# A change to a kernel

A Trainium2 kernel in raw Bass. Each change is traced through the code before it is run; then its result is given, and at the end why.

## The inputs

From the reference program:

~~~python
D_MODEL = 1024
BATCH = 1
SEQ = 512
DEPTH = 1
HEAD_DIM = 64
NSA_HEADS = 8
NSA_KV_GROUPS = 2
FOX_HEADS = 8
ROT_DIM = HEAD_DIM // 4
ROPE_THETA = 500000.0
CMP_BLOCK = 32
CMP_STRIDE = 16
SEL_BLOCK = 64
N_SEL = 8
WINDOW = 512
Q_BLOCK = 128
N_EXPERTS = 32
TOP_K = 4
D_FF = D_MODEL
SWIGLU_ALPHA = 1.702
SWIGLU_LIMIT = 7.0
MOE_BLOCK = 128
NORM_EPS = 1e-6
NEG = -1e30
FORCE_BONUS = 1e4
NSA_Q = NSA_HEADS * HEAD_DIM
NSA_KV = NSA_KV_GROUPS * HEAD_DIM
NSA_GATE = NSA_HEADS * 3
FOX_W = FOX_HEADS * HEAD_DIM
IN_SIZES = [NSA_Q, NSA_KV, NSA_KV, NSA_KV, NSA_KV, NSA_KV, NSA_KV, NSA_GATE, FOX_W, FOX_W, FOX_W, FOX_HEADS, D_MODEL, D_MODEL]
IN_COLS = sum(IN_SIZES)
IN_SPLITS = [int(v) for v in np.cumsum(IN_SIZES)[:-1]]
kernel_name = 'hybrid_nsa_fox_moe_block'
_drawn_inputs = setup_inputs
def setup_inputs(seed: int = 0) -> dict:
    key = jax.random.key(seed)
    ks = jax.random.split(key, 20)
    L, D, E, F = DEPTH, D_MODEL, N_EXPERTS, D_FF
    nrm = lambda k, shape: jax.random.normal(k, shape, jnp.float32)
    return {
        'x': nrm(ks[0], (BATCH, SEQ, D)),
        'positions': jax.random.randint(ks[1], (BATCH, 1), 0, 1024, jnp.int32) + jnp.arange(SEQ, dtype=jnp.int32)[None, :],
        'norm1_g': 1.0 + 0.02 * nrm(ks[2], (L, D)),
        'w_in': nrm(ks[3], (L, D, IN_COLS)) * D ** -0.5,
        'cmp_pos_emb': 0.1 * nrm(ks[4], (L, 2, CMP_BLOCK, HEAD_DIM)),
        'cmp_w1': nrm(ks[5], (L, 2, CMP_BLOCK * HEAD_DIM, HEAD_DIM)) * (CMP_BLOCK * HEAD_DIM) ** -0.5,
        'cmp_w2': nrm(ks[6], (L, 2, HEAD_DIM, HEAD_DIM)) * HEAD_DIM ** -0.5,
        'fox_f_bias': 2.0 + 0.5 * nrm(ks[7], (L, FOX_HEADS)),
        'w_proj_nsa': nrm(ks[8], (L, NSA_Q, D)) * NSA_Q ** -0.5,
        'w_proj_fox': nrm(ks[9], (L, FOX_W, D)) * FOX_W ** -0.5,
        'w_out': nrm(ks[10], (L, D, D)) * D ** -0.5,
        'norm2_g': 1.0 + 0.02 * nrm(ks[11], (L, D)),
        'router_w': nrm(ks[12], (L, D, E)) * D ** -0.5,
        'router_b': 0.01 * nrm(ks[13], (L, E)),
        'expert_w1': nrm(ks[14], (L, E, D, 2 * F)) * D ** -0.5,
        'expert_b1': 0.01 * nrm(ks[15], (L, E, 2 * F)),
        'expert_w2': nrm(ks[16], (L, E, F, D)) * F ** -0.5,
        'expert_b2': 0.01 * nrm(ks[17], (L, E, D)),
        'norm_f_g': 1.0 + 0.02 * nrm(ks[18], (D,)),
    }
def setup_inputs(seed=0):
    import zlib
    import numpy as np
    out = dict(_drawn_inputs(seed))
    spreads = {}
    factors = {'expert_b1': 8.0, 'expert_b2': 8.0, 'norm_f_g': 2.908}
    for name, (base, spread) in spreads.items():
        noise = np.random.default_rng([zlib.crc32(name.encode()), seed]).standard_normal(out[name].shape)
        drawn = base * np.exp(spread * noise) if base else spread * noise
        out[name] = __import__('jax').numpy.asarray(drawn.astype(out[name].dtype))
    for name, factor in factors.items():
        out[name] = (out[name] * factor).astype(out[name].dtype)
    return out
~~~

## The kernel

This version passes the check below. Parts that the changes do not touch are left out, as marked.

~~~python
from contextlib import ExitStack
import numpy as np
import concourse.bass as bass
from concourse import mybir
F32 = mybir.dt.float32
BF16 = mybir.dt.bfloat16
F16 = mybir.dt.float16
I32 = mybir.dt.int32
ALU = mybir.AluOpType
ACT = mybir.ActivationFunctionType
AX = mybir.AxisListType
P = 128
S = 512
D = 1024
NT = S // P
NK = D // P
DH = 64
NH = 8
G = 2
HPG = NH // G
CB, CS = 32, 16
NC = (S - CB) // CS + 1
ROT = DH // 4
# ... lines 24 to 39 left out
SCALE = DH ** -0.5
ALPHA, LIMIT = 1.702, 7.0
SIZES = [NH * DH] + [G * DH] * 6 + [NH * 3] + [NH * DH] * 3 + [NH, D, D]
# ... lines 43 to 45 left out
N_VW = P + NH * 3 + NH
NCP = 32
# ... lines 48 to 57 left out
class Steps:
    def __init__(self, eng, sem):
        self.eng, self.sem, self.n, self.turn = eng, sem, 0, 0
    def link(self, ins):
        ins.then_inc(self.sem, 1)
        self.n += 1
        self.eng.wait_ge(self.sem, self.turn + self.n)
    def enter(self, i, per):
        self.turn, self.first, self.per = i * per, self.n, per
    def leave(self, turns):
# ... lines 68 to 78 stand in the diff
GATES_PRE = NK - PAIRS
class Fills:
    def __init__(self, start, names, i=0):
        self.bank = dict(names)
        self.at = {}
        self.per = {W0: 0, W1: 0}
# ... lines 85 to 88 left out
    def __call__(self, name):
        b = self.bank[name]
        return b, self.at[name] + self.i * self.per[b]
class PreFills:
    def __call__(self, name):
        n = PRE.index(name)
        return n % BANKS, n // BANKS
def later(start, names, turns):
    return {b: start[b] + turns * sum(bank == b for _, bank in names) for b in (W0, W1)}
N_NSA = {b: sum(n % BANKS == b for n in range(len(PRE))) for b in (W0, W1)}
N_NSA_LAST = later(N_NSA, NSA_BODY, PAIRS - 1)
# ... lines 100 to 106 stand in the diff
                 expert_b2, norm_f_g, rope_freqs, out):
    with ExitStack() as ctx:
        def sb(name, shape, dt=F32):
            return ctx.enter_context(nc.sbuf_tensor(name, shape, dt))
# ... lines 111 to 117 left out
        ring = sb("ring", [P, 12, 2048])
# ... lines 119 to 132 left out
        w_c1 = staged(o2, 2, 16, DH)
        w_c2 = staged(o2 + 2 * 16 * DH, 2, DH)
        pos_c = staged(o2 + 2 * 16 * DH + 2 * DH, 2, 16)
        w_fox = staged(0, 3, NK, P)
        xs = sb("xs", [P, NT, D])
        hT = sb("hT", [P, NK, S])
        mixT = sb("mixT", [P, NK, S])
# ... lines 140 to 143 left out
        xn = mix_f.rearrange("p (t d) -> p t d", t=NT)
        oT_nsa = sb("oT_nsa", [P, PAIRS, S])
        oT_fox = sb("oT_fox", [P, PAIRS, S])
        kT_sel_all = sb("kT_sel", [P, G, S])
# ... lines 148 to 153 stand in the diff
        q_plain, q_rope, q_fox, k_fox = (qk[:, n, :] for n in range(4))
        decay_lo, decay_hi = qk[:, 0:2, :].rearrange("p a s -> p (a s)"), mix_f[:, 2 * P_LEN:]
        def decay_of(h, t):
            w = P * (t + 1)
# ... lines 158 to 162 left out
        v_fox = sb("v_fox", [P, NT, P])
        rope_pT = sb("rope_pT", [P, 2 * S + 2 * P_LEN])
        rope_cos, rope_sin = (rope_pT[:, S * n:S * n + S] for n in range(2))
        pT_f = rope_pT[:, 2 * S:]
        pT = pT_f.rearrange("p (a b) -> p a b", a=2)
        kv_c = pT_f[:, 0:4 * S].rearrange("p (k g s) -> p k g s", k=2, g=G)
        pcT = sb("pcT", [P, S])
        pc = sb("pc", [P, NT, 2, NCP])
        mask = sb("mask", [P, S])
# ... lines 172 to 178 stand in the diff
        g1 = sb("g1", [P, NK])
        f_bias = sb("f_bias", [P, NH])
        st = sb("st", [P, 64])
        ss1, rs1, tmp1, tmp2 = st[:, 0:4], st[:, 4:8], st[:, 8:12], st[:, 12:16]
        mx, ngm, sums, wts = (st[:, 16 + 8 * k:24 + 8 * k].rearrange("p (a b) -> p a b", a=2) for k in range(4))
        cmx, csum = (st[:, 48 + 8 * k:56 + 8 * k].rearrange("p (t h) -> p t h", t=NT) for k in range(2))
        lf = sb("lf", [P, 3, NT, NH])
# ... lines 186 to 188 left out
        hid = pcT[:, 0:3 * G * NC].rearrange("p (m g c) -> p m g c", m=3, g=G)
        hbias = sb("hbias", [P, 1])
        freq = sb("freq", [P, 1])
        ang = oT_nsa[:, :, :]
        ps = ctx.enter_context(nc.psum_tensor("ps", [P, 8, 512], F32))
        o_bank = ps[:, O_BANK, :]
        def work(b):
            return ps[:, b, :]
        def scores(h, t):
            bank, at = {3: (3 * h, 0), 2: (3 * h + 1, 0), 0: (3 * h + 1, 384), 1: (SHARED, 2 * P * h)}[t]
            return ps[:, bank, at:at + P * (t + 1)]
# ... lines 200 to 213 left out
        consts = sem("consts")
# ... lines 215 to 217 left out
        pe_took, pool_took, dve_took = sem("pe_took"), sem("pool_took"), sem("dve_took")
# ... lines 219 to 223 left out
        work_full = [sem("work_full%d" % b) for b in range(BANKS)]
        work_free = [sem("work_free%d" % b) for b in range(BANKS)]
        angles = sem("angles")
        sines = sem("sines")
        raw_k_ready = sem("raw_k_ready")
        pool_rope = sem("pool_rope")
        rope_done = sem("rope_done")
# ... lines 231 to 236 left out
        q_ready = sem("q_ready")
# ... lines 238 to 314 left out
        pc_f = pc[:, :, :, :].rearrange("p t h c -> p (t h c)")
# ... lines 316 to 322 left out
        HC, HC_FIRST, FIRST_X, SLOTS_AT, SECOND_X = 0, 3, 2, 6, 7
# ... lines 324 to 341 left out
        up_now, down_now = (now_b[:, 32 * n:32 * n + w // TG].unsqueeze(2) for n, w in enumerate((UP_B, DOWN_B)))
# ... lines 343 to 353 left out
        def slabs_of(slots):
            return [slab(k, h) for k in slots for h in range(2)]
        def up_slab(rows, j):
# ... lines 357 to 362 stand in the diff
        router_loaded = sem("router_loaded")
        mix_full = sem("mix_full")
        mix_sig = sem("mix_sig")
# ... lines 366 to 432 left out
        def _(sp):
# ... lines 434 to 440 left out
            for g in range(G):
                sp.dma_start(freq[DH * g:DH * (g + 1), :], rope_freqs[:, :]).then_inc(pos_loaded, 16)
            sp.dma_start(pos_i, positions[0:1, :].partition_broadcast(P)).then_inc(pos_loaded, 16)
            for j in range(2):
                sp.dma_start(w_c1[:, j, :, :], cmp_w1[0, j].rearrange("(l p) h -> p l h", p=P)).then_inc(w_cmp_loaded, 16)
                sp.dma_start(w_c2[DH * j:DH * (j + 1), j, :], cmp_w2[0, j]).then_inc(w_cmp_loaded, 16)
                sp.dma_start(pos_c[:, j, :], cmp_pos_emb[0, j].rearrange("(l two) d -> (two d) l", two=2),
                             allow_slow_non_contiguous=True)\
                  .then_inc(w_cmp_loaded, 16)
            def load_q(i):
# ... lines 451 to 462 stand in the diff
                load_gate(c, c % 2)
# ... lines 464 to 469 stand in the diff
            with sp.Fori(0, PAIRS - 2) as i:
# ... lines 471 to 476 stand in the diff
            def load_fox(j, part):
                at = (C_FQ, C_FK, C_FV)[part]
                sp.dma_start(w_fox[:, part, :, :], w_in_v[:, :, bass.ds(at + P * j, P)])\
                  .then_inc(w_fv_loaded if part == 2 else w_fqk_loaded, 16)
            def load_decay(j):
                for h in range(2):
                    sp.dma_start(decay_k[h], decay_d[1, bass.ds(2 * j + h, 1), :].partition_broadcast(P)).then_inc(decay_rows, 16)
            for part in range(3):
                load_fox(0, part)
# ... lines 486 to 491 stand in the diff
                    b, n = fills(name)
                    sp.wait_ge(work_full[b], n + 1)
                    load_fox(j, part)
# ... lines 495 to 500 left out
            with sp.Fori(0, PAIRS - 2) as j:
# ... lines 502 to 504 left out
            b, n = Fills(N_FOX, FOX_BODY, PAIRS - 2)("fv")
            sp.wait_ge(work_full[b], n + 1)
            sp.wait_ge(decay_rows, 32 * PAIRS)
            def load_mix(c, b):
                w, s = w_mix[b], w_mix_loaded[b]
                for a in range(G):
                    src = w_proj_nsa[0].rearrange("(a i d) n -> a d i n", a=G, d=DH)[a]
                    sp.dma_start(w["pn"][a * DH:(a + 1) * DH, :, :], src[:, :, bass.ds(P * c, P)]).then_inc(s, 16)
                src = w_proj_fox[0].rearrange("(k p) n -> p k n", p=P)
                sp.dma_start(w["pf"][:, :, :], src[:, :, bass.ds(P * c, P)]).then_inc(s, 16)
            for b in range(2):
                load_mix(b, b)
            sp.wait_ge(pT_free, 3 * PAIRS + 1)
# ... lines 518 to 532 left out
            def load_pair(e, u):
                if u < NK // 2:
                    src = expert_w1[0].rearrange("e (p u c) n -> e p u (c n)", p=P, c=2)
                else:
                    src = expert_w2[0].rearrange("e (p u c) n -> e p u (c n)", p=P, c=4)
                at = u % (NK // 2)
                slot = (W1_FIRST if isinstance(e, int) and e == 0 else W1_LATER)[u] if u < NK // 2 else W2_SLOTS[at]
                src = src[bass.ds(e, 1), :, at, :] if not isinstance(e, int) else src[e:e + 1, :, at, :]
                sp.dma_start(pair_slot(slot), src.rearrange("e p n -> (e p) n")).then_inc(slabs_loaded[u], 16)
            def load_lone(c):
                src = expert_w1[0].rearrange("e (p c) n -> e p c n", p=P)[0, :, c, :]
                sp.dma_start(FIRST_SLABS[c], src).then_inc(lone_loaded[c - LONE][0], 16)
# ... lines 545 to 551 left out
            b, n = Fills(N_FOX_LAST, FOX_LAST)("gf")
            sp.wait_ge(work_full[b], n + 1)
# ... lines 554 to 586 left out
            def load_last_w2():
                for s in range(NK // 2):
                    src = expert_w2[0].rearrange("e (p s c) n -> e p s (c n)", p=P, c=2)[E - 1:E, :, s, :]
                    sp.wait_ge(w1_used, NK * (E - 1) + s // 2 * 2 + 2)
                    sp.dma_start(slab(W2_LAST[s // 2], s % 2), src.rearrange("e p n -> (e p) n")).then_inc(*last_load(s))
# ... lines 592 to 601 left out
            with sp.Fori(0, MAX_EXTRA) as o:
                with sp.If(total > o):
# ... lines 604 to 606 left out
                    sp.sem_inc(sp_took, 1)
                    for c in range(NK):
                        src = expert_w1[0].rearrange("e (p c) n -> e p c n", p=P)[bass.ds(e, 1), :, c, :]
                        sp.dma_start(ring[:, c, :], src.rearrange("e p n -> (e p) n")).then_inc(ov_w, 16)
                    for c in range(4):
                        src = expert_w2[0].rearrange("e (p s k) n -> e p s (k n)", p=P, k=2)[bass.ds(e, 1), :, c, :]
                        sp.dma_start(ring[:, NK + c, :], src.rearrange("e p n -> (e p) n")).then_inc(ov_w, 16)
                    sp.wait_ge(ov_y, 32 * o + 32)
                    sp.sem_inc(sp_took, 1)
# ... lines 616 to 624 left out
        def _(pool):
            step = Steps(pool, pool_step)
            def take(semaphore, value):
                pool.wait_ge(semaphore, value)
                pool.sem_inc(pool_took, 1)
            step.link(pool.memset(ident[:, :], 0.0))
            pool.affine_select(out=ident[:, :], in_=ident[:, :], compare_op=ALU.not_equal, fill=1.0, base=0,
                               pattern=[[-1, P]], channel_multiplier=1).then_inc(consts, 1)
            step.link(pool.memset(hbias[:, :], -0.5))
            step.link(pool.memset(mask[:, :], 0.0))
# ... lines 635 to 652 stand in the diff
            step.link(pool.memset(cmp_neg[:, :, :, :], 0.0))
            step.link(pool.memset(cmp_one[:, :, :, :], 1.0))
            for m, fill in ((cmp_neg, NEG), (cmp_one, 0.0)):
                pool.affine_select(out=m[:, :, :, :], in_=m[:, :, :, :], compare_op=ALU.is_ge, fill=fill, base=1 - CB,
                                   pattern=[[P, NT], [0, 2], [-CS, NCP]], channel_multiplier=1).then_inc(consts, 1)
            step.link(pool.memset(kT_cmp[:, :], 0.0))
            step.link(pool.memset(v_cmp[:, :], 0.0))
            pool.memset(ones8, 1.0).then_inc(consts, 1)
            def rope_part(src):
                pool.tensor_tensor(ropeT, src, rope_cos[:, :], ALU.mult).then_inc(pool_rope, 1)
            pool.wait_ge(sines, 2)
            for n, src in enumerate((q_plain, q_rope)):
                pool.wait_ge(raw_k_ready, n + 1)
                if n:
                    pool.wait_ge(rope_done, n)
                rope_part(src)
            pool.wait_ge(q_ready, 1)
            pool.wait_ge(rope_done, 2)
            rope_part(q_plain)
            def nsa(i, last):
                take(cmp_weighted, i + 1)
                pool.tensor_tensor(pc[:, :, :, :], pc[:, :, :, :], cmp_one[:, :, :, :], ALU.mult).then_inc(cmp_masked, 1)
                if not last:
                    take(rope_done, i + 3)
                    take(q_ready, i + 2)
                    rope_part(q_plain)
            with pool.Fori(0, PAIRS - 1) as i:
                nsa(i, False)
            nsa(PAIRS - 1, True)
            def decays(j):
                take(decay_rows, 32 * j + 32)
                for h in range(2):
                    for t in range(NT):
                        w, n = P * (t + 1), 2 * j + h
                        ins = pool.tensor_scalar(decay_of(h, t), decay_k[h][:, 0:w], c_query[:, t, n:n + 1], None, ALU.add)
# ... lines 688 to 693 left out
            take(rope_done, PAIRS + 2)
            take(decay_ready, 2)
            take(scores_ready, 8 * 2 * PAIRS)
            decays(0)
            for j in range(1, PAIRS):
                take(max_ready, 4 * PAIRS + 2 * j)
# ... lines 700 to 707 left out
            step.link(pool.affine_select(out=earlier, in_=earlier, compare_op=ALU.is_gt, fill=0.0, base=0,
                                         pattern=[[1, P]], channel_multiplier=-1))
            step.link(pool.iota(value[:, :, :, 0], pattern=[[-P, NT], [0, E]], base=S, channel_multiplier=-1,
# ... lines 711 to 713 left out
            step.link(pool.iota(pad_of, pattern=[[0, 1]], base=0, channel_multiplier=1,
                                allow_small_or_imprecise_dtypes=True))
            pool.iota(slot_no, pattern=[[1, CAP]], base=-int(UNPLACED), channel_multiplier=0,
# ... lines 717 to 802 left out
            pool.sem_inc(ov_over, 1)
            with pool.Fori(0, MAX_EXTRA) as o:
                with pool.If(total > o):
# ... lines 806 to 820 left out
                    pool.sem_inc(ov_over, 1)
        @block.scalar
        def _(act):
            def evacuated(fills, name, ops):
                b, n = fills(name)
                act.wait_ge(work_full[b], n + 1)
                for out_ap, at, *scale in ops:
                    src = at(work(b))
                    last = act.activation(out_ap, src, ACT.Copy, scale=scale[0] if scale else 1.0)
                last.then_inc(work_free[b], 1)
# ... lines 831 to 836 left out
            pre = PreFills()
            act.wait_ge(small_loaded, 16)
            for c in range(0, NK, 2):
                b, n = pre("hT%d" % c)
                act.wait_ge(work_full[b], n + 1)
                act.activation(hT[:, c, :], work(b), ACT.Copy, scale=g1[:, c:c + 1]).then_inc(work_free[b], 1)
            for k, name in enumerate(("kc", "vc")):
                b, n = pre(name)
                act.wait_ge(work_full[b], n + 1)
                for g in range(G):
                    src = work(b)[g * DH:(g + 1) * DH, :]
                    act.activation(kv_c[0:DH, k, g, :], src, ACT.Copy).then_inc(act_step, 1)
                    last = act.activation(kv_c[DH:P, k, g, 0:S - 1], src[:, 1:S], ACT.Copy)
                last.then_inc(work_free[b], 1)
                if k == 0:
                    act.wait_ge(angles, 1)
                    act.activation(rope_sin[:, :], ang[:, 0, :], ACT.Sin).then_inc(sines, 1)
                    act.activation(rope_cos[:, :], ang[:, 1, :], ACT.Sin).then_inc(sines, 1)
            for name, dst in (("ks", q_plain), ("kw", q_rope)):
                b, n = pre(name)
                act.wait_ge(work_full[b], n + 1)
                act.activation(dst, work(b), ACT.Copy).then_inc(work_free[b], 1)
                act.wait_ge(work_free[b], n + 1)
                act.sem_inc(raw_k_ready, 1)
            b, n = pre("vs")
            act.wait_ge(work_full[b], n + 1)
            act.activation(v_sel[:, :, :], work(b).rearrange("p (t c) -> p t c", t=NT), ACT.Copy)\
               .then_inc(work_free[b], 1)
            for k in range(2):
                b, n = pre("vw%d" % k)
                act.wait_ge(work_full[b], n + 1)
                src, tt = work(b)[:, 0:2 * N_VW].rearrange("p (t n) -> p t n", t=2), slice(2 * k, 2 * k + 2)
                act.activation(lf[:, 0, tt, :], src[:, :, N_VW - NH:], ACT.Copy).then_inc(act_step, 1)
                act.activation(v_win[:, tt, :], src[:, :, 0:P], ACT.Copy).then_inc(act_step, 1)
                act.activation(gates[:, :, tt].rearrange("p n t -> p t n"), src[:, :, P:N_VW - NH], ACT.Sigmoid)\
                   .then_inc(work_free[b], 1)
            def take_gate(fills, c, n, name):
                b, k = fills(name)
                dst = gate_raw[:, c, n, :] if isinstance(c, int) else \
                    gate_raw[:, bass.ds(c, 1), n, :].rearrange("p a s -> p (a s)")
                act.wait_ge(work_full[b], k + 1)
                act.activation(dst, work(b), ACT.Copy).then_inc(work_free[b], 1)
            def take_gates(c):
                take_gate(pre, c, 0, "gn%d" % c)
                take_gate(pre, c, 1, "gf%d" % c)
# ... lines 882 to 889 left out
            take_gates(2)
            def take_q(fills, name, dst, scale):
                b, n = fills(name)
# ... lines 893 to 898 stand in the diff
            def exps(u, h):
                act.wait_ge(max_ready, 2 * u + h + 1)
                for t in range(NT):
# ... lines 902 to 914 left out
            act.sem_inc(o_free, 1)
# ... lines 916 to 920 left out
            def take_o(to, n, values):
                act.wait_ge(pT_free, values + 1)
                act.activation(to[:, n, :] if isinstance(n, int) else
                               to[:, bass.ds(n, 1), :].rearrange("p a s -> p (a s)"), o_bank, ACT.Copy).then_inc(o_free, 1)
            def nsa(i, last):
                f = Fills(N_NSA_LAST, NSA_LAST) if last else Fills(N_NSA, NSA_BODY, i)
                act.wait_ge(cmp_shifted, i + 1)
                act.activation(pc[:, :, :, :], pc[:, :, :, :], ACT.Exp).then_inc(cmp_exp, 1)
# ... lines 929 to 931 left out
                else:
                    act.wait_ge(pool_rope, i + 3)
                    take_q(f, "q", q_plain, SCALE)
                    act.sem_inc(q_ready, 1)
                softmax(2 * i + 1)
                if last:
                    take_q(f, "fk", k_fox, 1.0)
                    act.sem_inc(fox_qk_ready, 1)
                else:
                    take_gate(f, GATES_PRE + i, 0, "gn")
                take_o(oT_nsa, i, 2 * i + 2)
                if not last:
                    take_gate(f, GATES_PRE + i, 1, "gf")
            with act.Fori(0, PAIRS - 1) as i:
                nsa(i, False)
            nsa(PAIRS - 1, True)
            def fox(j, last):
                f = Fills(N_FOX_LAST, FOX_LAST) if last else Fills(N_FOX, FOX_BODY, j)
                softmax(2 * PAIRS + j)
                if last:
                    take_gate(f, NK - 1, 0, "gn")
                else:
                    take_q(f, "fq", q_fox, SCALE)
                take_o(oT_fox, j, 2 * PAIRS + j + 1)
                if last:
                    take_gate(f, NK - 1, 1, "gf")
                else:
                    take_q(f, "fk", k_fox, 1.0)
                    act.sem_inc(fox_qk_ready, 1)
            with act.Fori(0, PAIRS - 1) as j:
# ... lines 962 to 967 left out
            for u in range(2 * NT):
                t, n = u // 2, u % 2
                half = slice(n * 512, (n + 1) * 512)
                act.wait_ge(x2_ready, u + 1)
                act.activation(junk, xs[:, t, half], ACT.Square, accum_out=ss_half[:, u:u + 1]).then_inc(squares, 1)
# ... lines 973 to 1011 left out
            act.sem_inc(ov_act, 2)
            with act.Fori(0, MAX_EXTRA) as o:
                with act.If(total > o):
# ... lines 1015 to 1021 left out
                    for n, cols in enumerate((slice(0, 512), slice(512, 768))):
# ... lines 1023 to 1037 left out
        def _(pe):
            def bank(fills, name):
                b, n = fills(name)
                if not (isinstance(n, int) and n == 0):
                    pe.wait_ge(work_free[b], n)
                return work(b), work_full[b]
            def matmuls(dst, lhs, rhs, n):
                for c in range(n):
                    last = pe.matmul(dst, lhs(c), rhs(c), start=(c == 0), stop=(c == n - 1))
                return last
            pre = PreFills()
            pe.wait_ge(consts, 1)
            for t in range(NT):
# ... lines 1051 to 1054 left out
                for c in range(NK):
                    w, full = bank(pre, "hT%d" % c)
                    last = pe.transpose(w[:, t * P:(t + 1) * P], xn[:, t, c * P:(c + 1) * P], ident[:, :])
                    if t == NT - 1:
                        last.then_inc(full, 1)
            def first_hT(c):
                pe.wait_ge(work_free[c], 1)
                return hT[:, c, :]
# ... lines 1063 to 1065 left out
            for name, at in (("kc", C_KC), ("vc", C_VC), ("ks", C_KS), ("kw", C_KW)):
                if name == "ks":
                    pe.wait_ge(w_small_loaded, 32)
                w, full = bank(pre, name)
                matmuls(w, small(at, P), first_hT if name == "kc" else lambda c: hT[:, c, :], NK).then_inc(full, 1)
            for name, src, n, tiles in (("vs", small(C_VS, P), P, range(NT)), ("vw0", small(C_VW, N_VW), N_VW, (0, 1)),
                                        ("vw1", small(C_VW, N_VW), N_VW, (2, 3))):
                w, full = bank(pre, name)
                for k, t in enumerate(tiles):
                    last = matmuls(w[:, k * n:(k + 1) * n], lambda c: hT[:, c, t * P:(t + 1) * P], src, NK)
                last.then_inc(full, 1)
            def project_gate(fills, name, b, n):
                w, full = bank(fills, name)
                matmuls(w, lambda c: w_gate[b][n][:, c, :], lambda c: hT[:, c, :], NK).then_inc(full, 1)
            def project_gates(c):
                pe.wait_ge(w_gate_loaded[c % 2], 32 * (c // 2) + 32)
# ... lines 1082 to 1095 stand in the diff
                last = pe.transpose(w[0:NH, t * P:(t + 1) * P], lf[:, 2, t, :], ident[:, :])
            last.then_inc(full, 1)
            project_gates(1)
            pe.wait_ge(w_cmp_loaded, 16 * 6)
            w, full = bank(pre, "hkv")
            n = G * NC
            for l in range(CB // 2):
                for k in range(2):
                    pe.matmul(w[DH * k:DH * (k + 1), 0:n].rearrange("p (g c) -> p g c", g=G), w_c1[:, k, l, :],
                              kv_c[:, k, :, 2 * l:2 * l + CS * (NC - 1) + 1:CS], start=(l == 0), stop=(l == CB // 2 - 1))
            for l in range(CB // 2):
                for k in range(2):
                    last = pe.matmul(w[DH * k:DH * (k + 1), n:n + 1], w_c1[:, k, l, :], pos_c[:, k, l:l + 1],
                                     start=(l == 0), stop=(l == CB // 2 - 1))
            last.then_inc(full, 1)
            w, full = bank(pre, "cq")
# ... lines 1112 to 1114 left out
            last.then_inc(full, 1)
            project_gates(2)
            w, full = bank(pre, "kcmp")
            pe.wait_ge(hid_ready, 1)
            for g in range(G):
                last = pe.matmul(w[DH * g:DH * (g + 1), NCP * g:NCP * g + NC], w_c2[0:DH, 0, :], hid[0:DH, 0, g, :],
                                 start=True, stop=True)
            last.then_inc(full, 1)
            w, full = bank(pre, "vcmp")
            for g in range(G):
                last = pe.matmul(w[NCP * g:NCP * g + NC, DH * g:DH * (g + 1)], hid[DH:P, 0, g, :], w_c2[DH:P, 1, :],
                                 start=True, stop=True)
            last.then_inc(full, 1)
            def project_q(fills, n):
                pe.wait_ge(w_q_loaded, n)
                w, full = bank(fills, "q")
# ... lines 1131 to 1138 stand in the diff
                    if (h, t) == (0, 1):
                        pe.wait_ge(scores_ready, 8 * u + 1)
                    pe.matmul(scores(h, t), q[rows, t * P:(t + 1) * P], k[rows, 0:P * (t + 1)],
                              start=True, stop=True).then_inc(scores_ready, 1)
            def turned(u):
                pe.wait_ge(normed_lo, 4 * u + 4)
                for h, k in ((0, 0), (0, 1), (0, 2), (1, 2), (1, 0), (1, 1)):
                    if h == 0 and k == 2:
                        pe.wait_ge(normed, 4 * u + 4)
                    for n, (kt, t) in enumerate(PT_FILLS[k]):
# ... lines 1149 to 1151 left out
            def valued(u, v, first, last):
                for n, kt in enumerate((0, 1, 3, 2)):
# ... lines 1154 to 1158 left out
                    for h in range(2):
                        ins = pe.matmul(o_bank[h * DH:(h + 1) * DH, kt * P:S], v[:, kt, h * DH:(h + 1) * DH],
                                        pT[:, h, at:at + S - kt * P], start=(first and n == 0), stop=(last and n == 3))
                ins.then_inc(pT_free, 1)
            for b in range(BANKS):
                pe.wait_ge(work_free[b], (len(PRE) - b + BANKS - 1) // BANKS)
            pe.sem_inc(pT_free, 1)
            pe.wait_ge(rope_done, 3)
            pe.wait_ge(cmp_ready, 2)
            def part(fills, name, w_c, first, end):
                b, _ = fills(name)
                w, full = bank(fills, name) if first == 0 else (work(b), work_full[b])
                for c in range(first, end):
                    ins = pe.matmul(w, w_c(c), hT[:, c, :], start=(c == 0), stop=(c == NK - 1))
                if end == NK:
                    ins.then_inc(full, 1)
            def part_gate(fills, name, b, n, first, end):
                part(fills, name, lambda c: w_gate[b][n][:, c, :], first, end)
            def part_q(fills, loaded, first, end):
                if first == 0:
                    pe.wait_ge(w_q_loaded, loaded)
                part(fills, "q", lambda c: w_q[:, c, :], first, end)
            def part_fox(fills, j, k, first, end):
                if first == 0 and k == 0:
                    pe.wait_ge(w_fqk_loaded, 32 * j + 32)
                part(fills, ("fq", "fk")[k], lambda c: w_fox[:, k, c, :], first, end)
            def part_fox_v(fills, j, first, end):
                if first == 0:
                    pe.wait_ge(w_fv_loaded, 16 * j + 16)
                b, _ = fills("fv")
                w, full = bank(fills, "fv") if first == 0 else (work(b), work_full[b])
                for t in range(first, end):
                    ins = matmuls(w[:, t * P:(t + 1) * P], lambda c: hT[:, c, t * P:(t + 1) * P],
                                  lambda c: w_fox[:, 2, c, :], NK)
                if end == NT:
                    ins.then_inc(full, 1)
            def nsa(i, last):
                f = Fills(N_NSA_LAST, NSA_LAST) if last else Fills(N_NSA, NSA_BODY, i)
                pe.wait_ge(rope_done, i + 3)
                w, full = bank(f, "cmp")
                for t in range(NT):
                    ins = pe.matmul(w[:, t * 2 * NCP:(t + 1) * 2 * NCP], q_plain[:, t * P:(t + 1) * P], kT_cmp[:, :],
                                    start=True, stop=True)
                ins.then_inc(full, 1)
                scored(2 * i, q_rope, kT_sel)
# ... lines 1204 to 1210 left out
                else:
                    pe.wait_ge(w_gate_loaded[0], 32 * (GATES_PRE // 2) + 32 * i + 32)
                    part_gate(f, "gn", 0, 0, 0, 2)
                pe.wait_ge(o_free, i + 1)
                valued(2 * i, v_sel, True, False)
                scored(2 * i + 1, q_rope, kT_win)
                w, full = bank(f, "pc")
                pe.sem_inc(pe_took, 1)
                pe.wait_ge(cmp_masked, i + 1)
                pe.sem_inc(pe_took, 1)
                for t in range(NT):
                    ins = pe.transpose(w[0:2 * NCP, t * P:(t + 1) * P], pc[:, t, :, :].rearrange("p h c -> p (h c)"), ident[:, :])
                ins.then_inc(full, 1)
                if last:
# ... lines 1225 to 1237 stand in the diff
                valued(2 * i + 1, v_win, False, True)
# ... lines 1239 to 1245 stand in the diff
            def fox(j, last):
                f = Fills(N_FOX_LAST, FOX_LAST) if last else Fills(N_FOX, FOX_BODY, j)
                u = 2 * PAIRS + j
                pe.wait_ge(fox_qk_ready, j + 1)
                scored(u, q_fox, k_fox)
                if last:
                    pe.wait_ge(w_gate_loaded[1], 32 * (GATES_PRE // 2) + 32)
                    part_gate(f, "gn", 1, 0, 0, NK)
# ... lines 1254 to 1256 left out
                if last:
                    part_gate(f, "gf", 1, 1, 0, 2)
                else:
                    part_fox(f, j + 1, 1, 0, 2)
                pe.wait_ge(o_free, PAIRS + j + 1)
                pe.wait_ge(fox_v_ready, j + 1)
                valued(u, v_fox, True, True)
                if last:
                    part_gate(f, "gf", 1, 1, 2, NK)
# ... lines 1266 to 1268 left out
            with pe.Fori(0, PAIRS - 1) as j:
                fox(j, False)
            fox(PAIRS - 1, True)
            for b in (W0, W1):
                pe.wait_ge(work_free[b], N_WORK[b])
            pe.wait_ge(o_free, 1 + 2 * PAIRS)
            pe.sem_inc(mix_used, 2)
            pe.sem_inc(mix_free, 2)
            with pe.Fori(0, NK // 2) as i:
                for b in range(2):
# ... lines 1279 to 1281 left out
                    matmuls(ps[:, 4 * b + 2, :], lambda c: w["pn"][:, c, :], lambda c: oT_nsa[:, c, :], PAIRS)
                    matmuls(ps[:, 4 * b + 3, :], lambda c: w["pf"][:, c, :], lambda c: oT_fox[:, c, :], PAIRS)\
# ... lines 1284 to 1302 left out
            def count_earlier(t):
                pe.wait_ge(chosen_ready, t + 1)
                def counted(to, own, first, end, tiles):
                    for s in tiles:
                        ins = pe.matmul(to[:, first:end], own if s == t else ones, chosen[:, s, first:end],
# ... lines 1308 to 1358 left out
            def turn_first_x(n=0):
                first, end = ((0, FIRST), (FIRST, CAP))[n]
                w, to = end - first, (ps[:, FIRST_X, :], ps[:, SECOND_X, 256:512])[n]
# ... lines 1362 to 1503 left out
            def second_last(b):
                pe.wait_ge(b_last_ready, 2)
                for n, w in enumerate((512, 256)):
# ... lines 1507 to 1540 left out
        def _(dve):
            step = Steps(dve, dve_step)
            def take(semaphore, value):
                dve.wait_ge(semaphore, value)
                dve.sem_inc(dve_took, 1)
            def mean_square(to, ss, eps):
                return dve.tensor_scalar(to, ss, 1.0 / D, eps, ALU.mult, ALU.add)
# ... lines 1548 to 1564 left out
            pre = PreFills()
            for c in range(1, NK, 2):
                b, n = pre("hT%d" % c)
                dve.wait_ge(work_full[b], n + 1)
                dve.tensor_scalar(hT[:, c, :], work(b), g1[:, c:c + 1], None, ALU.mult).then_inc(work_free[b], 1)
# ... lines 1570 to 1575 stand in the diff
                step.link(dve.tensor_scalar(turns_, turns_, MAGIC, -MAGIC, ALU.add, ALU.add))
                step.link(dve.scalar_tensor_tensor(ang[:, k, :], turns_, -PI1, a0, ALU.mult, ALU.add))
                step.link(dve.scalar_tensor_tensor(ang[:, k, :], turns_, -PI2, ang[:, k, :], ALU.mult, ALU.add))
                step.link(dve.scalar_tensor_tensor(ang[:, k, :], turns_, -PI3, ang[:, k, :], ALU.mult, ALU.add))
                step.link(dve.tensor_scalar(ang[:, k, :], ang[:, k, :], shift * TWO_PI, 3.1415925, ALU.add, ALU.min))
                step.link(dve.tensor_scalar(ang[:, k, :], ang[:, k, :], -3.1415925, None, ALU.max))
            dve.sem_inc(angles, 1)
            for k in range(2):
                b, n = pre("vw%d" % k)
                dve.wait_ge(work_free[b], n + 1)
            step.link(dve.tensor_tensor(lf[:, 0, :, :], lf[:, 0, :, :],
                                        f_bias[:, :].unsqueeze(1).broadcast_to([P, NT, NH]), ALU.add))
            dve.scalar_tensor_tensor(lf[:, 1, :, :], lf[:, 0, :, :], -1.0, lf[:, 0, :, :], ALU.mult, ALU.max)\
               .then_inc(arg_ready, 1)
            dve.wait_ge(func_ready, 1)
            dve.tensor_scalar(lf[:, 1, :, :], lf[:, 1, :, :], 1.0, None, ALU.add).then_inc(arg_ready, 1)
# ... lines 1592 to 1609 stand in the diff
            dve.wait_ge(work_full[b], n + 1)
            dve.tensor_tensor_scan(decay[:, 0, :], ones8, work(b)[0:NH, :], 0.0, ALU.mult, ALU.add)\
               .then_inc(work_free[b], 1)
            dve.wait_ge(work_free[b], n + 1)
            dve.tensor_scalar(decay[:, 1, :], decay[:, 0, :], -1.0, None, ALU.mult).then_inc(decay_ready, 1)
            b, n = pre("hkv")
            dve.wait_ge(work_full[b], n + 1)
            step.link(dve.tensor_copy(hbias[:, :], work(b)[:, G * NC:G * NC + 1]))
            z, t, a = (hid[:, m, :, :].rearrange("p g c -> p (g c)") for m in range(3))
            dve.tensor_scalar(z, work(b)[:, 0:G * NC], hbias[:, 0:1], None, ALU.add).then_inc(work_free[b], 1)
            dve.wait_ge(work_free[b], n + 1)
# ... lines 1621 to 1627 left out
            b, n = pre("cq")
            dve.wait_ge(work_full[b], n + 1)
            dve.tensor_copy(c_query.rearrange("p t n -> p (t n)"), work(b)[:, 0:NT * NH]).then_inc(work_free[b], 1)
            dve.wait_ge(work_free[b], n + 1)
            dve.sem_inc(decay_ready, 1)
            b, n = pre("kcmp")
            dve.wait_ge(work_full[b], n + 1)
            for g in range(G):
                rows, cols = slice(DH * g, DH * (g + 1)), slice(NCP * g, NCP * g + NC)
                last = dve.tensor_copy(kT_cmp[rows, cols], work(b)[rows, cols])
            last.then_inc(work_free[b], 1)
            b, n = pre("vcmp")
            dve.wait_ge(work_full[b], n + 1)
            for g in range(G):
                rows, cols = slice(NCP * g, NCP * g + NC), slice(DH * g, DH * (g + 1))
                last = dve.tensor_copy(v_cmp[rows, cols], work(b)[rows, cols])
# ... lines 1644 to 1650 stand in the diff
                    take(scores_ready, 8 * u + n)
                    dve.tensor_tensor_reduce(scores(h, t), scores(h, t), added(h, t), 1.0, -3e38,
                                             ALU.add, ALU.max, mx[:, h, t:t + 1]).then_inc(dve_step, 1)
                    step.n += 1
# ... lines 1655 to 1691 left out
            dve.wait_ge(consts, 5)
# ... lines 1693 to 1697 left out
            def nsa(i, last):
                f = Fills(N_NSA_LAST, NSA_LAST) if last else Fills(N_NSA, NSA_BODY, i)
                b, n = f("cmp")
                whole = csum.unsqueeze(3).broadcast_to([P, NT, 2, NCP])
                dve.wait_ge(work_full[b], n + 1)
                dve.tensor_tensor(flat(pc[:, :, :, :]), work(b)[:, 0:NT * 2 * NCP], flat(cmp_neg[:, :, :, :]), ALU.add)\
                   .then_inc(work_free[b], 1)
                dve.wait_ge(work_free[b], n + 1)
                step.link(dve.tensor_reduce(cmx, pc[:, :, :, :], AX.X, ALU.max))
                dve.tensor_tensor(pc[:, :, :, :], pc[:, :, :, :], cmx.unsqueeze(3).broadcast_to([P, NT, 2, NCP]),
# ... lines 1708 to 1710 left out
                step.link(dve.tensor_reduce(csum, pc[:, :, :, :], AX.X, ALU.add))
# ... lines 1712 to 1716 left out
                dve.tensor_tensor(pc[:, :, :, :], pc[:, :, :, :], whole, ALU.mult).then_inc(cmp_weighted, 1)
                take_pT(2 * i)
                maxima(2 * i + 1, causal)
                b, n = f("pc")
                dve.wait_ge(work_full[b], n + 1)
# ... lines 1722 to 1728 stand in the diff
            with dve.Fori(0, PAIRS - 1) as i:
                step.enter(i, DVE_NSA)
                nsa(i, False)
                step.leave(PAIRS - 1)
            nsa(PAIRS - 1, True)
            def take_v(f):
                b, n = f("fv")
                dve.wait_ge(work_full[b], n + 1)
                dve.tensor_copy(v_fox[:, :, :], work(b).rearrange("p (t c) -> p t c", t=NT)).then_inc(work_free[b], 1)
                dve.wait_ge(work_free[b], n + 1)
                dve.sem_inc(fox_v_ready, 1)
            take_v(Fills(N_NSA_LAST, NSA_LAST))
            def fox(j, last):
                u = 2 * PAIRS + j
# ... lines 1743 to 1748 left out
            with dve.Fori(0, PAIRS - 1) as j:
                step.enter(j, DVE_FOX)
                fox(j, False)
                step.leave(PAIRS - 1)
            fox(PAIRS - 1, True)
# ... lines 1754 to 1848 left out
            def take_first_x(n):
                groups = slice(*((0, FIRST // TG), (FIRST // TG, NG))[n])
                wide = [P, NK, groups.stop - groups.start, TG]
                src = (ps[:, FIRST_X, :], ps[:, SECOND_X, 256:512])[n]
# ... lines 1853 to 1968 left out
            def expert(e, b, landed):
# ... lines 1970 to 1979 left out
                dve.sem_inc(hc_free, 1)
# ... lines 1981 to 2019 left out
            with dve.Fori(0, MAX_EXTRA) as o:
                with dve.If(total > o):
# ... lines 2022 to 2051 left out
                    dve.sem_inc(ov_dve, 1)
                    dve.wait_ge(ov_pe, 5 * o + 4)
                    dve.wait_ge(b_up_ready, E + o + 1)
                    for n, (to, half) in enumerate(((gt_b, hc_g[0]), (up_b, hc_u[0]))):
                        biased(to, half, n).then_inc(ov_part, 1)
# ... lines 2057 to 2060 left out
                    dve.sem_inc(ov_dve, 1)
# ... lines 2062 to 2102 left out
def kernel(**inputs):
# ... lines 2104 to 2108 left out
    freqs[:ROT, 0] = np.tile(500000.0 ** (-np.arange(0, ROT, 2) / ROT), 2).astype(np.float32)
# ... lines 2110 to 2116 left out
~~~

## The check

Each version is built for the chip and then run in the instruction-level simulator with its race detector on. The run must end, and the outputs must be finite and agree with the reference within bounds. A version can fail by a data race, a semaphore race, a deadlock, NaN or inf, wrong values, a read of memory that it has not written, or a refusal by the build. The simulator fills memory that was never written with NaN and refuses most reads of bytes that still belong to an earlier tile.

## Change 1, to the kernel above

~~~diff
--- before.py
+++ after.py
@@ -68,11 +68,11 @@
         assert self.n - self.first == self.per, (self.n - self.first, self.per)
         self.turn, self.n = 0, self.first + turns * self.per
 PAIRS = NH // 2
-PRE = (["hT%d" % c for c in range(NK)] + ["kc", "vc", "ks", "kw", "vs", "vw0", "vw1", "gn0", "gf0", "swks", "swkw",
-       "ffT", "gn1", "gf1", "hkv", "cq", "gn2", "gf2", "kcmp", "vcmp", "q", "gn3", "gf3", "swq"])
+PRE = (["hT%d" % c for c in range(NK)] + ["kc", "vc", "ks", "kw", "vs", "vw0", "vw1", "gn0", "gf0",
+       "ffT", "gn1", "gf1", "hkv", "cq", "gn2", "gf2", "kcmp", "vcmp", "q", "gn3", "gf3"])
 BANKS = 8
 SHARED, O_BANK, W0, W1 = 2, 5, 6, 7
-NSA_BODY = [("cmp", W1), ("q", W0), ("gn", W1), ("pc", W0), ("swq", W0), ("gf", W0)]
+NSA_BODY = [("cmp", W1), ("q", W0), ("gn", W1), ("pc", W0), ("gf", W0)]
 NSA_LAST = [("cmp", W1), ("fq", W0), ("fk", W1), ("pc", W0), ("fv", W0)]
 FOX_BODY = [("fq", W0), ("fk", W1), ("fv", W0)]
 FOX_LAST = [("gn", W0), ("gf", W1)]
@@ -100,7 +100,7 @@
 N_FOX = later(N_NSA_LAST, NSA_LAST, 1)
 N_FOX_LAST = later(N_FOX, FOX_BODY, PAIRS - 1)
 N_WORK = later(N_FOX_LAST, FOX_LAST, 1)
-DVE_NSA = 27
+DVE_NSA = 28
 DVE_FOX = 9
 def hybrid_block(nc, x, positions, norm1_g, w_in, cmp_pos_emb, cmp_w1, cmp_w2, fox_f_bias, w_proj_nsa,
                  w_proj_fox, w_out, norm2_g, router_w, router_b, expert_w1, expert_b1, expert_w2,
@@ -148,6 +148,7 @@
         kT_win_all = sb("kT_win", [P, G, S])
         kT_sel, kT_win = kT_sel_all[:, 0, :], kT_win_all[:, 0, :]
         decay_k = [kT_sel_all[:, 1, :], kT_win_all[:, 1, :]]
+        rot = decay_k
         v_sel = sb("v_sel", [P, NT, P])
         v_win = sb("v_win", [P, NT, P])
         qk = sb("qk", [P, 4, S])
@@ -172,7 +173,6 @@
         cmp_neg = sb("cmp_neg", [P, NT, 2, NCP])
         cmp_one = sb("cmp_one", [P, NT, 2, NCP])
         ident = sb("ident", [P, P])
-        swap = sb("swap", [P, P])
         kT_cmp = sb("kT_cmp", [P, G * NCP])
         v_cmp = sb("v_cmp", [G * NCP, P])
         gates = sb("gates", [P, NH * 3, NT])
@@ -357,6 +357,7 @@
             return rows.rearrange("p (n j m) -> p n j m", n=2, j=4)[:, :, j, :]
         FIRST_SLABS = slabs_of(W1_FIRST[0:2]) + [hT_f[:, 2 * D:4 * D], rope_pT[:, 0:2 * D], mix_f[:, 0:2 * D], xs_f[:, 0:2 * D]]
         LONE = 4
+        rot_loaded = [angles, sines]
         w_mix_loaded = [sem("w_mix_loaded%d" % b) for b in range(2)]
         w_o_loaded = sem("w_o_loaded")
         b_loaded = sem("b_loaded")
@@ -451,12 +452,22 @@
                 for a in range(G):
                     sp.dma_start(w_q[:, :, a * DH:(a + 1) * DH],
                                  w_in_v[:, :, bass.ds(C_Q + a * HPG * DH + i * DH, DH)]).then_inc(w_q_loaded, 16)
+            def swap_halves(src, to):
+                half = ROT // 2
+                for g in range(G):
+                    for k in range(2):
+                        at, other = DH * g + half * k, DH * g + half * (1 - k)
+                        sp.dma_start(rot[to][at:at + half, :], src[other:other + half, :]).then_inc(rot_loaded[to], 16)
             def load_gate(c, b):
                 for n, at in enumerate((C_GN, C_GF)):
                     sp.dma_start(w_gate[b][n], w_in_v[:, :, bass.ds(at + P * c, P)]).then_inc(w_gate_loaded[b], 16)
             load_gate(0, 0)
             load_q(0)
             load_gate(1, 1)
+            sp.wait_ge(consts, 3)
+            for n, src in enumerate((q_plain, q_rope)):
+                sp.wait_ge(raw_k_ready, n + 1)
+                swap_halves(src, n)
             for c in range(2, GATES_PRE + 1):
                 b, n = PreFills()("gf%d" % (c - 2))
                 sp.wait_ge(work_full[b], n + 1)
@@ -464,6 +475,9 @@
             b, n = PreFills()("q")
             sp.wait_ge(work_full[b], n + 1)
             load_q(1)
+            sp.wait_ge(rope_done, 1)
+            sp.wait_ge(q_ready, 1)
+            swap_halves(q_plain, 0)
             b, n = PreFills()("gf3")
             sp.wait_ge(work_full[b], n + 1)
             load_gate(NK - 1, 1)
@@ -471,6 +485,9 @@
                 b, n = Fills(N_NSA, NSA_BODY, i)("q")
                 sp.wait_ge(work_full[b], n + 1)
                 load_q(i + 2)
+                sp.wait_ge(rope_done, i + 3)
+                sp.wait_ge(q_ready, i + 2)
+                swap_halves(q_plain, 0)
                 b, n = Fills(N_NSA, NSA_BODY, i)("gf")
                 sp.wait_ge(work_full[b], n + 1)
                 load_gate(i + GATES_PRE + 1, 0)
@@ -486,6 +503,10 @@
             sp.wait_ge(decay_ready, 1)
             sp.dma_start(decay_d[1], decay[:, 1, :]).then_inc(decay_stored, 16)
             sp.wait_ge(decay_stored, 16)
+            sp.wait_ge(rope_done, PAIRS + 1)
+            sp.wait_ge(q_ready, PAIRS)
+            swap_halves(q_plain, 0)
+            sp.wait_ge(rope_done, PAIRS + 2)
             load_decay(0)
             def next_fox(fills, j):
                 for part, name in enumerate(("fq", "fk", "fv")):
@@ -635,18 +656,8 @@
             tri = mask[:, S - P:S]
             pool.affine_select(out=tri, in_=tri, compare_op=ALU.is_ge, fill=NEG, base=0,
                                pattern=[[-1, P]], channel_multiplier=1).then_inc(consts, 1)
-            step.link(pool.memset(swap[:, :], 0.0))
-            half = ROT // 2
-            for g in range(G):
-                lo, hi = (swap[:, DH * g + half * k:DH * g + half * (k + 1)] for k in range(2))
-                step.link(pool.affine_select(out=lo, in_=lo, compare_op=ALU.not_equal, fill=-1.0,
-                                             base=-half - DH * g, pattern=[[-1, half]], channel_multiplier=1))
-                ins = pool.affine_select(out=hi, in_=hi, compare_op=ALU.not_equal, fill=1.0,
-                                         base=-DH * g, pattern=[[-1, half]], channel_multiplier=1)
-                if g:
-                    ins.then_inc(consts, 1)
-                else:
-                    step.link(ins)
+            step.link(pool.memset(rot[0], 0.0))
+            pool.memset(rot[1], 0.0).then_inc(consts, 1)
             for t in range(NT):
                 pool.wait_ge(mean_sq, t + 1)
                 pool.tensor_tensor(tmp1[:, t:t + 1], ss1[:, t:t + 1], hbias[:, :], ALU.pow).then_inc(power, 1)
@@ -893,6 +904,7 @@
                 act.wait_ge(work_full[b], n + 1)
                 act.activation(dst, work(b), ACT.Copy, scale=scale).then_inc(work_free[b], 1)
                 act.wait_ge(work_free[b], n + 1)
+            act.wait_ge(rope_done, 1)
             take_q(pre, "q", q_plain, SCALE)
             act.sem_inc(q_ready, 1)
             take_gates(3)
@@ -1082,14 +1094,6 @@
                 project_gate(pre, "gn%d" % c, c % 2, 0)
                 project_gate(pre, "gf%d" % c, c % 2, 1)
             project_gates(0)
-            pe.wait_ge(consts, 3)
-            def swapped(fills, name, src):
-                w, full = bank(fills, name)
-                pe.sem_inc(pe_took, 1)
-                pe.matmul(w, swap[:, :], src, start=True, stop=True).then_inc(full, 1)
-            pe.wait_ge(raw_k_ready, 2)
-            swapped(pre, "swks", q_plain)
-            swapped(pre, "swkw", q_rope)
             w, full = bank(pre, "ffT")
             pe.wait_ge(lf_ready, 1)
             for t in range(NT):
@@ -1131,8 +1135,6 @@
                 matmuls(w, lambda c: w_q[:, c, :], lambda c: hT[:, c, :], NK).then_inc(full, 1)
             project_q(pre, 32)
             project_gates(3)
-            pe.wait_ge(q_ready, 1)
-            swapped(pre, "swq", q_plain)
             def scored(u, q, k):
                 for h, t in SCORE_ORDER:
                     rows = slice(DH * h, DH * (h + 1))
@@ -1225,13 +1227,12 @@
                     part_fox(f, 0, 1, 2, NK)
                 else:
                     part_gate(f, "gn", 0, 0, 2, NK)
-                    pe.wait_ge(q_ready, i + 2)
-                    swapped(f, "swq", q_plain)
+                    part_gate(f, "gf", 0, 1, 0, 1)
                 turned(2 * i + 1)
                 if last:
                     part_fox_v(f, 0, 0, 1)
                 else:
-                    part_gate(f, "gf", 0, 1, 0, 2)
+                    part_gate(f, "gf", 0, 1, 1, 3)
                 b, n = f("pc")
                 pe.wait_ge(work_free[b], n + 1)
                 pe.matmul(o_bank, v_cmp[:, :], pcT[0:2 * NCP, :], start=False, stop=False)
@@ -1239,7 +1240,7 @@
                 if last:
                     part_fox_v(f, 0, 1, NT)
                 else:
-                    part_gate(f, "gf", 0, 1, 2, NK)
+                    part_gate(f, "gf", 0, 1, 3, NK)
             with pe.Fori(0, PAIRS - 1) as i:
                 nsa(i, False)
             nsa(PAIRS - 1, True)
@@ -1570,6 +1571,9 @@
             dve.wait_ge(pos_loaded, 64)
             turns_, a0, posf = ang[:, 2, :], ang[:, 3, :], ang[:, 3, :]
             step.link(dve.tensor_copy(posf, pos_i))
+            for g in range(G):
+                lo = freq[DH * g:DH * g + ROT // 2, :]
+                step.link(dve.tensor_scalar(lo, lo, -1.0, None, ALU.mult))
             step.link(dve.tensor_scalar(a0, posf, freq[:, 0:1], None, ALU.mult))
             for k, shift in enumerate((0.0, 0.25)):
                 step.link(dve.tensor_scalar(turns_, a0, 1.0 / TWO_PI, shift, ALU.mult, ALU.add))
@@ -1592,18 +1596,16 @@
             dve.wait_ge(func_ready, 2)
             dve.scalar_tensor_tensor(lf[:, 2, :, :], lf[:, 0, :, :], 0.0, lf[:, 1, :, :], ALU.min, ALU.subtract)\
                .then_inc(lf_ready, 1)
-            def rope(fills, name, dst):
-                b, n = fills(name)
-                dve.wait_ge(work_full[b], n + 1)
-                dve.tensor_tensor(dst, work(b), rope_sin[:, :], ALU.mult).then_inc(work_free[b], 1)
-                dve.wait_ge(work_free[b], n + 1)
+            def rope(n, dst, nth=1):
+                dve.wait_ge(rot_loaded[n], 32 * G * nth + n + 1)
+                step.link(dve.tensor_tensor(dst, rot[n], rope_sin[:, :], ALU.mult))
             def rope_add(dst, count):
                 dve.wait_ge(pool_rope, count)
                 dve.tensor_tensor(dst, dst, ropeT, ALU.add).then_inc(rope_done, 1)
             dve.wait_ge(sines, 2)
-            rope(pre, "swks", kT_sel)
+            rope(0, kT_sel)
             rope_add(kT_sel, 1)
-            rope(pre, "swkw", kT_win)
+            rope(1, kT_win)
             rope_add(kT_win, 2)
             dve.wait_ge(consts, 6)
             b, n = pre("ffT")
@@ -1644,7 +1646,7 @@
             last.then_inc(work_free[b], 1)
             dve.wait_ge(work_free[b], n + 1)
             dve.sem_inc(cmp_ready, 2)
-            rope(pre, "swq", q_rope)
+            rope(0, q_rope, 2)
             rope_add(q_rope, 3)
             def maxima(u, added):
                 def maximum(h, t, n):
@@ -1722,7 +1724,7 @@
                 dve.tensor_copy(pcT[0:2 * NCP, :], work(b)[0:2 * NCP, :]).then_inc(work_free[b], 1)
                 weigh(2 * i + 1, gate_of(i, 0, 2), gate_of(i, 1, 2))
                 if not last:
-                    rope(f, "swq", q_rope)
+                    rope(0, q_rope, i + 3)
                 take_pT(2 * i + 1)
                 if not last:
                     rope_add(q_rope, i + 4)
~~~

### Trace

1. The diff, hunk by hunk.
- PRE loses swks, swkw, swq (32 names become 29); NSA_BODY loses swq. Banks and counts are renumbered.
- DVE_NSA goes from 27 to 28.
- `rot = decay_k`: slot 1 of kT_sel_all and kT_win_all. `swap` is removed.
- `rot_loaded = [angles, sines]`: two existing semaphores.
- SP: `swap_halves` issues four 8-partition SBUF-to-SBUF DMAs, each +16 on rot_loaded[to]. It has five call sites, gated by consts, raw_k_ready, rope_done and q_ready. `rope_done >= PAIRS + 2` now precedes load_decay(0).
- Pool: two memsets of rot replace the swap matrix; one consts increment remains.
- ACT: `rope_done >= 1` before take_q "q".
- PE: `swapped` and its waits go; the "gf" parts become 0-1, 1-3, 3-8.
- DVE: negates 8 freq rows per group; `rope` reads rot[n] after a rot_loaded wait.

2. Counts. `rope` now holds one step.link, so a non-last nsa body gains one link: 27 + 1 = 28, matching DVE_NSA. The pool block had one consts increment (g = 1) and still has one, the third, so `sp.wait_ge(consts, 3)` covers the rot[1] memset, and step.link covers rot[0]. Partitions 16-63 and 80-127 of rot stay zero until load_decay.

3. Semaphore `angles` (rot_loaded[0]). Increments: `dve.sem_inc(angles, 1)`, then 64 per swap into rot[0]. DVE waits 32·2·nth + 1: 65, 129, then 193, 257, 321 for i = 0, 1, 2. SP swaps into rot[0] five times: ks, q0, loop i = 0, 1, final; total 321. Can ACT's `wait_ge(angles, 1)` be met by a DMA? The first swap needs raw_k_ready 1, which ACT gives later in its own stream, so no. Each later swap waits on a rope_done that follows the previous DVE wait, so one batch is in flight at a time.

4. Semaphore `sines` (rot_loaded[1]). Increments: two ACT Sin activations (+1 each), then four DMAs for `swap_halves(q_rope, 1)`, total 66. `rope(1, kT_win)` waits 64 + 1 + 1 = 66, the full sum, which is unambiguous. Two other waits exist: `pool.wait_ge(sines, 2)` and `dve.wait_ge(sines, 2)`. Can a DMA increment meet these?
- The DMAs are issued after `sp.wait_ge(raw_k_ready, 2)`.
- ACT gives raw_k_ready 2 after `act.activation(dst, work(b), ACT.Copy).then_inc(work_free[b], 1)` and `act.wait_ge(work_free[b], n + 1)` for kw.
- That wait is on the completion of the kw copy. No ACT line waits on `sines`; the Sin activations only precede the copy in ACT's queue.
- The Trainium skill (PSUM — Partial Sum Buffer) states that the ScalarE queue is strict FIFO. It states in-order completion for matmuls only, and does not say it for ScalarE.
- SP's own waits, consts 3 and raw_k_ready, carry no wait on sines either.
So no semaphore chain puts the two +1 increments before the DMA increments. The Trainium skill (DMA: Bandwidth & Descriptors) states that for an HWDGE DMA on k engines the sequencer posts 16 − k at once. With 8 partitions k = 8, so sines jumps by 8 at issue. A wait for 2 can then be met by the Sin pair or by a DMA, and neither the pool nor the DVE wait is ordered before the DMA issue. Finding: a possible semaphore race on `sines >= 2`, closed only if ACT queue order counts as completion order.

5. Removed PE waits: consts 3, raw_k_ready 2, q_ready 1, q_ready i + 2, and the work_free waits of the swap banks. The PE reads q_plain for "cmp" after `pe.wait_ge(rope_done, i + 3)`. rope_done i + 3 follows pool_rope i + 3, which follows q_ready i + 1, so that read stays ordered.

6. Who reads raw ks in q_plain before take_q "q" overwrites it? The pool's rope_part and the first swap DMA. rope_done 1 follows rot_loaded 65 and pool_rope 1, and the new `act.wait_ge(rope_done, 1)` closes both.

7. Raw kw in q_rope is read by the pool (n = 1) and by the second swap. DVE overwrites it at `rope(0, q_rope, 2)`, after the wait for 66 and `rope_add(kT_win, 2)` with pool_rope 2. Both readers have finished.

8. Loop overwrite of q_plain. ACT in nsa(i) runs `act.wait_ge(pool_rope, i + 3)` and then take_q. Has the swap DMA of the previous q finished? ACT first waits `cmp_shifted >= i + 1`. DVE's nsa(0) follows `rope(0, q_rope, 2)` (wait 129), and nsa(1) follows wait 193. The cmp_shifted increment sits in omitted lines 1708-1710, inside nsa. The DMA read is complete if it is there. The PE "cmp" read precedes it through work_full.

9. Overwrite of rot[0] by later swaps. Swap q0 waits rope_done 1, after the linked read of rot[0]. Loop i = 0 waits rope_done 3 and q_ready 2; i = 1 waits 4 and 3; the final swap waits 5 and 4. Each rope_done follows the linked `tensor_tensor(dst, rot[n], ...)`. `rope_done >= 6` precedes load_decay(0), and total rope_done is 3 + 3 = 6, so it is reachable.

10. Overwrite of q_rope in the loop. Before, the swq bank put the PE's `scored(2 * i + 1, q_rope, kT_win)` ahead of the DVE write. Now DVE passes `work_full` for "pc", whose transposes follow those matmuls; matmuls complete in order, which covers it.

11. Deadlock? SP now blocks on raw_k_ready before load_gate(2). raw_k_ready needs angles, pos_loaded and the small weights, all issued earlier. SP's `q_ready >= 1` precedes the gf3 wait, and ACT gives q_ready before take_gates(3). In the loop, SP waits q_ready i + 2, which needs pool_rope i + 3, and the pool needs cmp_weighted, rope_done and q_ready of the previous trip. The final swap sits behind the load_fox(0) calls and the decay store; lines 477 onward show no wait on a later DVE step. PRE with 29 names: W0 (6) holds indices 6, 14, 22 and W1 holds 7, 15, 23, all computed by formula. Bank 5 now has 3 fills, (29 − 5 + 7) // 8 = 3. The earlier "gf" part needs work_free of "pc", which DVE gives before `rope`. No cycle appears.

12. Values and operands. Negated low frequencies give sin negated and cos unchanged, so row d < 8 gets x[d]cos − x[d+8]sin. The old matrix had −1 on the low columns, the same sign. The freq slices start at partitions 0 and 64. `rope` has two SBUF inputs, both at partition 0, fp32. The bank renumbering also meets omitted ACT lines 882-889, which are not checkable.

13. Weighing. Counts, WAR hazards on rot, q_plain and q_rope, and the signs close on printed lines. The one open item is step 4: `sines` now mixes compute increments with DMA increments, and two waits for the value 2 are not ordered against the DMA issue by any semaphore. It arises in the prologue. If ACT queue order is accepted, the version passes, with the loop q_plain overwrite as the next risk. The forecast is a semaphore race.

Verdict before the run: it fails with a semaphore race (chance of passing: 42 in 100).

### Result

The version passed the check. It also gave the right result on a Trainium2 chip.

## Why change 1 passed

A near version failed with a semaphore race:

~~~text
SemaphoreRace: DVE (I-4384) waits for semaphore $144 angles >= 65, which can be met by SP (I-78) (incremented it to 17), SP (I-79) (incremented it to 33), SP (I-80) (incremented it to 49), SP (I-81) (incremented it to 65) and also by SP (I-83) (incremented it to 81), SP (I-84) (incremented it to 97), SP (I-85) (incremented it to 113), SP (I-86) (incremented it to 129): on hardware the wait may pass after either.
~~~

From that version to this one:

~~~diff
--- before.py
+++ after.py
@@ -358,5 +358,5 @@
         FIRST_SLABS = slabs_of(W1_FIRST[0:2]) + [hT_f[:, 2 * D:4 * D], rope_pT[:, 0:2 * D], mix_f[:, 0:2 * D], xs_f[:, 0:2 * D]]
         LONE = 4
-        rot_loaded = angles
+        rot_loaded = [angles, sines]
         w_mix_loaded = [sem("w_mix_loaded%d" % b) for b in range(2)]
         w_o_loaded = sem("w_o_loaded")
@@ -458,5 +458,5 @@
                     for k in range(2):
                         at, other = DH * g + half * k, DH * g + half * (1 - k)
-                        sp.dma_start(rot[to][at:at + half, :], src[other:other + half, :]).then_inc(rot_loaded, 16)
+                        sp.dma_start(rot[to][at:at + half, :], src[other:other + half, :]).then_inc(rot_loaded[to], 16)
             def load_gate(c, b):
                 for n, at in enumerate((C_GN, C_GF)):
@@ -1597,14 +1597,14 @@
             dve.scalar_tensor_tensor(lf[:, 2, :, :], lf[:, 0, :, :], 0.0, lf[:, 1, :, :], ALU.min, ALU.subtract)\
                .then_inc(lf_ready, 1)
-            def rope(src, dst, nth):
-                dve.wait_ge(rot_loaded, 32 * G * nth + 1)
-                step.link(dve.tensor_tensor(dst, src, rope_sin[:, :], ALU.mult))
+            def rope(n, dst, nth=1):
+                dve.wait_ge(rot_loaded[n], 32 * G * nth + n + 1)
+                step.link(dve.tensor_tensor(dst, rot[n], rope_sin[:, :], ALU.mult))
             def rope_add(dst, count):
                 dve.wait_ge(pool_rope, count)
                 dve.tensor_tensor(dst, dst, ropeT, ALU.add).then_inc(rope_done, 1)
             dve.wait_ge(sines, 2)
-            rope(rot[0], kT_sel, 1)
+            rope(0, kT_sel)
             rope_add(kT_sel, 1)
-            rope(rot[1], kT_win, 2)
+            rope(1, kT_win)
             rope_add(kT_win, 2)
             dve.wait_ge(consts, 6)
@@ -1647,5 +1647,5 @@
             dve.wait_ge(work_free[b], n + 1)
             dve.sem_inc(cmp_ready, 2)
-            rope(rot[0], q_rope, 3)
+            rope(0, q_rope, 2)
             rope_add(q_rope, 3)
             def maxima(u, added):
@@ -1725,5 +1725,5 @@
                 weigh(2 * i + 1, gate_of(i, 0, 2), gate_of(i, 1, 2))
                 if not last:
-                    rope(rot[0], q_rope, i + 4)
+                    rope(0, q_rope, i + 3)
                 take_pT(2 * i + 1)
                 if not last:
~~~

The weakest place was the completion count of the swap DMAs. Each `swap_halves` call posts 4 × 16 = 64. The ks and kw batches are issued back to back, gated, after `sp.wait_ge(consts, 3)`, only by `sp.wait_ge(raw_k_ready, n + 1)`, so both can be in flight together. `rot_loaded = [angles, sines]` with `.then_inc(rot_loaded[to], 16)` counts them apart, and `32 * G * nth + n + 1` gives 65 on angles and 66 on sines, each the full sum possible at that point. Later batches on angles wait for a `rope_done` that follows the previous DVE wait.

The near version had `rot_loaded = angles`. Its message shows the wait for 65 met by I-78 to I-81 or by I-83 to I-86, which the counts (17 to 65, then 81 to 129) mark as the first two batches, ks and kw. The rule is in the message and in the Trainium skill, DMA: Bandwidth & Descriptors: DMAs in flight on one semaphore can fill each other's count, so a wait for only one batch's count can be met by another batch.

The waits `sines >= 2` raised no race. The kw DMAs are issued only after `act.wait_ge(work_free[b], n + 1)`, the completion of a copy queued behind both Sin activations on ScalarE. The checker likely counts that completion as covering the earlier increments; the message does not state this.

The trace in hindsight. Step 4 went wrong at "So no semaphore chain puts the two +1 increments before the DMA increments", and step 13 ranked it first. The chain is printed, with ScalarE queue order as its first link: both Sin `then_inc(sines, 1)`, then the kw copy's `then_inc(work_free[b], 1)`, ACT's wait on it, `act.sem_inc(raw_k_ready, 1)`, SP's wait for 2. The step assumed, unchecked, that a later activation's completion says nothing of earlier ones on that FIFO queue. The unchanged code already rests on this: `last.then_inc(work_free[b], 1)` after the `kc` and `vc` copies frees a bank for several activations. The step also asked that the waits precede the DMA issue; it is enough that either the wait or the two increments precede it, and here the two increments do.

Step 3's one batch in flight is true for `angles`; ks and kw can overlap on their two semaphores, and no step named the split as the guard. Step 1 miscounted: `swap_halves` has four call sites, not five, and they issue six batches, five into rot[0] and one into rot[1].

To carry over. When a change counts several DMA batches on an existing semaphore, list which batches can be in flight together and check that each increment a wait does not count is ordered after that wait or after the increments it counts. For older, lower waits on that semaphore, check that the wait or the original increments come before the DMA issue, following completion waits on later instructions of the same engine.
